# A change to a kernel

A Trainium2 kernel in raw Bass. Each change is traced through the code before it is run; then its result is given, and at the end why.

## The inputs

From the reference program:

~~~python
D_MODEL = 1024
BATCH = 1
SEQ = 512
DEPTH = 2
DA_HEADS = 4
DA_QK = 64
DA_V = 2 * DA_QK
DA_WIDTH = DA_HEADS * DA_V
ROPE_DIM = DA_QK // 4
ROPE_THETA = 500000.0
Q_BLOCK = 128
SC_WIDTH = 256
SC_CONV = 3
S5_WIDTH = 256
S5_GROUP = 16
S5_GROUPS = S5_WIDTH // S5_GROUP
S5_STATE = 64
M2_HEADS = 4
M2_HEAD_DIM = 64
M2_WIDTH = M2_HEADS * M2_HEAD_DIM
M2_GROUPS = 2
M2_STATE = 128
M2_CONV = 4
M2_CHUNK = 128
M2_XBC = M2_WIDTH + 2 * M2_GROUPS * M2_STATE
D_MIX = DA_WIDTH + SC_WIDTH + S5_WIDTH + M2_WIDTH
OFF_Q = 0
OFF_K = OFF_Q + DA_WIDTH
OFF_V = OFF_K + DA_WIDTH
OFF_SC = OFF_V + DA_WIDTH
OFF_S5 = OFF_SC + 3 * SC_WIDTH
OFF_M2Z = OFF_S5 + S5_WIDTH
OFF_M2XBC = OFF_M2Z + M2_WIDTH
OFF_M2DT = OFF_M2XBC + M2_XBC
D_PROJ = OFF_M2DT + M2_HEADS
D_FF = 2816
FFN_CONV = 3
EPS = 1e-6
kernel_name = "hybrid_parallel_heads_diffattn_shortconv_s5_ssd"
~~~

The reference program's inputs, by name, type and shape:

~~~text
x: float32 [1, 512, 1024]
ln1_g: float32 [2, 1024]
w_in: float32 [2, 1024, 3588]
qk_norm_g: float32 [2, 2, 64]
da_lambda: float32 [2, 4, 64]
subln_g: float32 [2, 128]
sc_conv_w: float32 [2, 3, 256]
s5_lam_re: float32 [2, 16, 64]
s5_lam_im: float32 [2, 16, 64]
s5_log_dt: float32 [2, 16]
s5_b_re: float32 [2, 16, 64, 16]
s5_b_im: float32 [2, 16, 64, 16]
s5_c_re: float32 [2, 16, 16, 64]
s5_c_im: float32 [2, 16, 16, 64]
s5_d: float32 [2, 256]
s5_w_glu: float32 [2, 256, 256]
s5_b_glu: float32 [2, 256]
m2_conv_w: float32 [2, 4, 768]
m2_conv_b: float32 [2, 768]
m2_dt_bias: float32 [2, 4]
m2_a_log: float32 [2, 4]
m2_d: float32 [2, 4]
m2_norm_g: float32 [2, 256]
w_out: float32 [2, 1280, 1024]
ln2_g: float32 [2, 1024]
ffn_w_gate: float32 [2, 1024, 2816]
ffn_w_up: float32 [2, 1024, 2816]
ffn_conv_w: float32 [2, 3, 2816]
ffn_w_down: float32 [2, 2816, 1024]
~~~

## The kernel

This version passes the check below. Parts that the changes do not touch are left out, as marked.

~~~python
from contextlib import ExitStack
import numpy as np
import concourse.bass as bass
from concourse import mybir
F32 = mybir.dt.float32
F32R = mybir.dt.float32r
BF16 = mybir.dt.bfloat16
ALU = mybir.AluOpType
ACT = mybir.ActivationFunctionType
AX = mybir.AxisListType.X
L = 2
D, T, P = 1024, 512, 128
KD = D // P
NQ = T // P
HEADS, QK = 4, 64
ROPE = 16
THETA = 500000.0
SJ, SH = 8, 32
M2H, M2P = 4, 64
FF, FHALF = 22, 11
MIXA, MIXB, MIXC, MIXD = 0, 4, 6, 8
# ... lines 22 to 27 left out
EPS = 1e-6
NIN = 28
FINE, COARSE = 32, 16
NT = FINE + COARSE
NEG = -1e30
INV2PI = float(np.float32(1 / (2 * np.pi)))
ROUND = float(1.5 * 2**23)
C1 = 6.28125
C2 = float(np.float32(np.round((2 * np.pi - C1) * 2**21) / 2**21))
# ... lines 37 to 43 stand in the diff
PARAMS, _o = {}, 0
for _name, _n in [("g1", KD), ("g2", KD), ("qkg", 2), ("subg", 1), ("oneml", 1), ("scw", 6),
                  ("s5d", 2), ("bglu", 2), ("m2w", 24), ("m2b", 6),
                  ("dtb", M2H), ("alog", M2H), ("m2d", 2), ("m2g", 2), ("ffw", 3 * FF), ("wdt", KD * M2H)]:
    PARAMS[_name] = (_o, _n)
# ... lines 49 to 59 stand in the diff
        def sb(name, shape, dt=F32, at=None):
            size = int(np.prod(shape[1:])) * (2 if dt == BF16 else 4)
            size = -(-size // 32) * 32
            off = arena_end[0] if at is None else at
            if at is None:
                arena_end[0] += size
            offsets[name] = off
            return nc.alloc_sbuf_tensor_at(name, list(shape), dt, offset=base + off)
        def sem(name):
            return ctx.enter_context(nc.semaphore(name))
        offsets = {}
# ... lines 71 to 73 left out
        xh = sb("xh", [P, KD, T], F32R)
        xl = sb("xl", [P, KD, T], F32R)
        mh = sb("mh", [P, FHALF, T], F32R)
        ml = sb("ml", [P, FHALF, T], F32R)
        raw = sb("raw", [P, 2, FHALF * P])
        wh = sb("wh", [P, 2, FHALF * P], F32R)
        wl = sb("wl", [P, 2, FHALF * P], F32R)
        qk = sb("qk", [P, 8, T])
# ... lines 82 to 87 left out
        G = sb("G", [P, 6, T])
        rbc = sb("rbc", [P, T])
        ssum = sb("ssum", [P, T])
        sA, sB, sC, sD = [sb(f"s5{n}", [P, T], at=offsets["mh"] + i * T * 4) for i, n in enumerate("abcd")]
        uswap = sb("uswap", [P, 2, T], at=offsets["mh"] + MIXC * T * 4)
        s5im2 = sb("s5i", [P, T], at=offsets["ml"] + MIXC * T * 4)
        sE, rotc, rots, s5t = [sb(f"s5{n}", [P, T], at=offsets["ml"] + i * T * 4) for i, n in enumerate("efgh")]
# ... lines 95 to 112 stand in the diff
        cf = sb("cf", [P, 2, SJ, SH])
        wglu = sb("wglu", [P, 2, 256])
        xds = sb("xds", [P, NQ - 1, M2H, M2P])
        s5im = sb("s5im", [P, T], at=offsets["xds"])
        imag = (s5im, s5im2)
        hst = sb("hst", [P, NQ - 1, M2H, M2P])
        rot = sb("rot", [P, L, 2, SJ, NT])
        rho_all = sb("rho_all", [P, L, SJ])
        permg = sb("permg", [P, 2, P])
        par_all = sb("par_all", [P, L, NPAR])
        cst = sb("cst", [P, NCONST])
        rotary = sb("rotary", [P, 2, T])
        cbf = sb("cbf", [P, 2, P], BF16)
# ... lines 126 to 128 left out
        mlam_all = sb("mlam_all", [P, L])
        soft = sb("soft", [P, 2, 8])
        assert arena_end[0] <= arena_bytes, (arena_end[0], arena_bytes)
        bank = [ctx.enter_context(nc.psum_tensor(f"bank{b}", [P, T], F32)) for b in range(8)]
# ... lines 133 to 139 stand in the diff
        dve_free = [sem(f"dve_free{b}") for b in range(8)]
        act_free = [sem(f"act_free{b}") for b in range(8)]
# ... lines 142 to 148 stand in the diff
        dve_own, pool_own = sem("dve_own"), sem("pool_own")
        par_ready, setup_exp, setup_exp_done, phase_ready, phase_sin = [
            sem(n) for n in ("par_ready", "setup_exp", "setup_exp_done", "phase_ready", "phase_sin")]
        xh_full, sq_full, sq_free, xk_ready, rms_ready = [
            sem(n) for n in ("xh_full", "sq_full", "sq_free", "xk_ready", "rms_ready")]
        wdt_ready, dt_ready, dt_abs, dt_exp, adt_ready = [
            sem(n) for n in ("wdt_ready", "dt_ready", "dt_abs", "dt_exp", "adt_ready")]
        conv_out, xbc_silu, decay_go, decay_exp, z_silu = [
            sem(n) for n in ("conv_out", "xbc_silu", "decay_go", "decay_exp", "z_silu")]
        xbt_ready, logs_ready, m2_exp, mix_ready, mix_read = [
            sem(n) for n in ("xbt_ready", "logs_ready", "m2_exp", "mix_ready", "mix_read")]
        yz_ready, m2sq_ready, m2_rms = sem("yz_ready"), sem("m2sq_ready"), sem("m2_rms")
        tab_full, tab_free, cf_ready, s5_scanned = sem("tab_full"), sem("tab_free"), sem("cf_ready"), sem("s5_scanned")
        u_swapped = sem("u_swapped")
        s5w_ready, s5w_read, s5im_ready, s5x_ready, s5x_read, s5_summed, y_ready, gelu_done, glu_full = [
            sem(n) for n in ("s5w_ready", "s5w_read", "s5im_ready", "s5x_ready", "s5x_read", "s5_summed",
                             "y_ready", "gelu_done", "glu_full")]
        em_full, em_high, mixed_ready = sem("em_full"), sem("em_high"), sem("mixed_ready")
        sqk_ready, qk_rms, qk_done, v_ready = [sem(n) for n in ("sqk_ready", "qk_rms", "qk_done", "v_ready")]
        exp_go, exp_done, probs_ready, probs_turned = [
            sem(n) for n in ("exp_go", "exp_done", "probs_ready", "probs_turned")]
# ... lines 170 to 175 left out
            def nth(s, k=1):
                at[s.num] = at.get(s.num, 0) + k
                return at[s.num]
# ... lines 179 to 194 left out
        UNITS = []
        for _l in range(L):
            UNITS += [(G_FIRST, _l, i) for i in range(2)] + [(G_IN, _l, i) for i in range(NIN - 2)]
            UNITS += [(G_OE, _l, i) for i in range(8)] + [(G_OL, _l, i) for i in range(8)]
            for _h in range(2):
                UNITS += [(G_GU, _l, _h * 2 * FHALF + i) for i in range(2 * FHALF)]
                UNITS += [(G_DN, _l, _h * 8 + i) for i in range(8)]
        COLS = [group[1] for group, _, _ in UNITS]
        def unit_bank(s):
            return s % 4 if 2 <= s <= 9 else s % 2
# ... lines 205 to 226 stand in the diff
            for i in range(KD):
                sp.wait_ge(resid, L * 4 * KD - KD + i + 1)
                sp.dma_start(A["out"][:, i, :], x[:, i, :]).then_inc(out_done, 16)
            sp.wait_ge(out_done, 16 * KD)
        @blk.gpsimd
        def _(pool):
            nth = counter()
            own, owned = chain(pool_own)
            tt = nc.gpsimd.tensor_tensor
            unit = iter(range(len(UNITS)))
            temp_free = []
            def low():
                g = next(unit)
                p, cols = g % 2, COLS[g]
# ... lines 241 to 245 left out
            def table(l, j):
# ... lines 247 to 250 left out
                shape = [P, COARSE, FINE]
                cc, sc = [rot[:, l, i, j, FINE:NT].unsqueeze(2).broadcast_to(shape) for i in range(2)]
# ... lines 253 to 267 left out
            def s5_imaginary(l, j):
                cs, sn = [t[:, :] for t in tab[j % 2]]
                pool.wait_ge(s5w_ready, nth(s5w_ready, 2))
                if j > 1:
                    pool.wait_ge(s5_summed, l * SJ + j - 1)
# ... lines 273 to 276 left out
                pool.wait_ge(s5w_read, l * SJ + j + 1)
                tt(im, im, s5t[:, :], ALU.add).then_inc(s5im_ready, 1)
                temp_free.append((s5im_ready, l * SJ + j + 1))
            def output_matrix(l):
# ... lines 281 to 286 left out
                own(tt(t[1], c_im, f_im, ALU.mult))
                tt(t[2], c_re, f_im, ALU.mult)
                own(tt(t[3], c_im, f_re, ALU.mult))
# ... lines 290 to 300 stand in the diff
                    if s == 11 or s == 15 or s >= 17 and s % 2:
                        s5_imaginary(l, 0 if s == 11 else (s - 13) // 2)
                s5_imaginary(l, SJ - 1)
                for _ in range(16 + 2 * (2 * FHALF + 8)):
                    low()
        @blk.tensor
        def _(pe):
            mm = nc.tensor.matmul
# ... lines 309 to 311 left out
            number = iter(range(len(UNITS)))
            def claim(b, freed, k=1):
                if b in free_at:
                    pe.wait_ge(*free_at[b])
# ... lines 316 to 322 stand in the diff
                pe.wait_ge(wh_full, g + 1)
                claim(b, out)
                parts = [range(K)] if ready is None else [range(K - 1), [K - 1]]
# ... lines 326 to 335 stand in the diff
                        within()
                    if part == 0:
                        pe.wait_ge(wl_full, g + 1)
                    for k in ks:
                        w = mm(bank[b][:, :], wl[:, p, k * P:(k + 1) * P], hi[:, k, :], start=False, stop=(k == K - 1))
                w.then_inc(unit_done, 1)
# ... lines 342 to 348 stand in the diff
            def dt_rows():
                pe.wait_ge(wdt_ready, nth(wdt_ready))
                claim(5, dve_free[5])
# ... lines 352 to 363 left out
            def s5_in(l, j):
                if j == 0:
                    pe.wait_ge(unit_out, unit_out_of(l, 1))
# ... lines 367 to 465 left out
            def scores(n):
# ... lines 467 to 478 left out
                for b in banks:
                    mm(bank[b][:, last], cbf[:, 0, :], cbf[:, 1, :], start=False, stop=True).then_inc(dve_bank[b], 1)
            def turn(n):
# ... lines 482 to 485 left out
                w.then_inc(act_bank[4], 1)
# ... lines 487 to 495 left out
                    w.then_inc(dve_bank[5], 1)
            def head_sum(b):
# ... lines 498 to 510 stand in the diff
                    if s == 11:
                        m2_apply(0)
                for s in range(2, NIN):
                    unit(unit_bank(s), KD, xh, xl, xbc_silu if 2 <= s <= 7 else unit_out,
                         within=lambda: beside(s - 1))
# ... lines 516 to 554 left out
                        s5_in(l, (s - 12) // 2)
                    if s >= 17 and s % 2:
# ... lines 557 to 562 stand in the diff
                pe.wait_ge(s5im_ready, nth(s5im_ready))
                s5_imag(SJ - 1)
# ... lines 565 to 596 left out
        def _(act):
            fn = nc.scalar.activation
# ... lines 599 to 604 stand in the diff
                    p, cols = g % 2, COLS[g]
                    act.wait_ge(raw_full[p], 16 * (g // 2 + 1))
                    if g >= 2:
                        act.wait_ge(wh_free, g - 1)
                    fn(wh[:, p, 0:cols], raw[:, p, 0:cols], ACT.Copy).then_inc(wh_full, 1)
            def norm_tile(l, k, gain, arrived=None):
# ... lines 611 to 621 stand in the diff
                fn(out, bank[b][:, :], ACT.Ln, scale=1.0 / n, bias=eps).then_inc(act_free[b], 1)
                act.wait_ge(act_free[b], logged(act_free[b]))
                fn(out, out, ACT.Exp, scale=-0.5).then_inc(done, 1)
            def ln_exp_tables():
                nc.scalar.preload_act_table_set("natural_log_exp_and_others")
            def rms():
                ln_exp_tables()
                act.wait_ge(act_bank[7], nth(act_bank[7]))
                rsqrt_mean(rbc[:, :], 7, D, rms_ready)
# ... lines 631 to 659 stand in the diff
                    fn(m2buf[h % 2][1], bank[4][:, :], ACT.Exp).then_inc(m2_exp, 1)
                def m2_square(i):
                    act.wait_ge(yz_ready, nth(yz_ready))
                    fn(xbc[:, 2 + i, :], xbc[:, i, :], ACT.Square).then_inc(m2sq_ready, 1)
                def qk_square(t):
                    act.wait_ge(unit_out, unit_out_of(l, 16 + t))
                    fn(G[:, 2, :], G[:, t % 2, :], ACT.Square).then_inc(sqk_ready, 1)
                def s5_copy(j):
                    for k, (out, b) in enumerate(((sD, 2), (sB, 3))):
                        act.wait_ge(s5_scanned, nth(s5_scanned))
                        if j and k == 0:
                            act.wait_ge(s5w_read, l * SJ + j)
                        fn(out[:, :], bank[b][:, :], ACT.Copy).then_inc(s5w_ready, 1)
                def gelu(i):
                    act.wait_ge(y_ready, nth(y_ready))
                    fn(u[:, i, :], u[:, i, :], ACT.Gelu_apprx_tanh).then_inc(gelu_done, 1)
                    ln_exp_tables()
                def v_copy(h):
                    act.wait_ge(act_bank[4], nth(act_bank[4]))
                    fn(v[:, :, h * P:(h + 1) * P], bank[4][:, :].rearrange("p (t c) -> p t c", t=NQ),
# ... lines 680 to 685 stand in the diff
                    if 3 <= s <= 8:
                        act.wait_ge(conv_out, nth(conv_out))
                        fn(xbc[:, s - 3, :], bank[unit_bank(s - 1)][:, :], ACT.Silu).then_inc(xbc_silu, 1)
                    if s == 7:
                        act.wait_ge(decay_go, nth(decay_go))
                        fn(s16[:, 6, :], s16[:, 6, :], ACT.Exp)
                        fn(s16[:, 7, :], s16[:, 5, :], ACT.Exp).then_inc(decay_exp, 1)
                    if 8 <= s <= 9:
                        act.wait_ge(unit_out, unit_out_of(l, s))
                        fn(z[:, s - 8, :], z[:, s - 8, :], ACT.Silu).then_inc(z_silu, 1)
# ... lines 696 to 779 left out
                def ffn_tile(i, first):
# ... lines 781 to 783 left out
                    fn(G[:, 1, :], G[:, 0, :], ACT.Silu).then_inc(g_silu, 1)
                    prep()
                    act.wait_ge(h_ready, nth(h_ready))
                    fn(mh[:, i, :], G[:, 3, :], ACT.Copy).then_inc(h_high, 1)
# ... lines 788 to 793 stand in the diff
                if l + 1 < L:
                    for k in range(KD):
                        norm_tile(l + 1, k, "g1")
# ... lines 797 to 800 left out
        def _(dve):
            nth = counter()
            own, owned = chain(dve_own)
            tt, ts, stt = nc.vector.tensor_tensor, nc.vector.tensor_scalar, nc.vector.scalar_tensor_tensor
            copy = nc.vector.tensor_copy
            MUL, ADD, SUB = ALU.mult, ALU.add, ALU.subtract
            outs, sums = counter(), counter()
            freed = counter()
            def flat(ap):
                return ap.rearrange("p a b -> p (a b)")
# ... lines 811 to 820 stand in the diff
            def scaled(out, b):
                dve.wait_ge(unit_done, nth(unit_done))
                tt(out, bank[b][:, :], rbc[:, :], MUL).then_inc(unit_out, 1)
# ... lines 824 to 833 left out
            def taps_in_bank(b, p, weights, bias):
# ... lines 835 to 838 left out
                stt(out, pad[:, p, 5 - n:5 - n + T], weights[0], out, MUL, ADD).then_inc(conv_out, 1)
            def emit_low(tile, buf):
                dve.wait_ge(em_high, nth(em_high))
                tt(ml[:, tile, :], buf, mh[:, tile, :].bitcast(F32), SUB).then_inc(mixed_ready, 1)
            def residual(o, p):
                dve.wait_ge(unit_done, nth(unit_done))
                tt(x[:, o, :], x[:, o, :], bank[p][:, :], ADD).then_inc(resid, 1)
# ... lines 846 to 852 left out
            def parameters(l):
                w = par_of(l, "wdt", 0, KD * M2H)
                copy(flat(wdth[:]), w)
# ... lines 856 to 861 stand in the diff
                dve.wait_ge(dve_bank[5], nth(dve_bank[5]))
                tt(G[0:M2H, 5, :], bank[5][0:M2H, :], rbc[0:M2H, :], MUL).then_inc(dve_free[5], 1)
# ... lines 864 to 866 left out
            def m2_dt(l):
# ... lines 868 to 874 left out
                stt(e, raw_dt, -1.0, a, MUL, ALU.max).then_inc(dt_abs, 1)
# ... lines 876 to 885 left out
            def m2_series():
                sq, q = s16[:, 9, :], small(2)
                dve.wait_ge(dve_own, owned())
# ... lines 889 to 891 left out
            def m2_steps():
                a, s, q = s16[:, 0, :], s16[:, 2, :], small(2)
                by_head = [P, NQ, M2H]
                dve.wait_ge(dve_own, owned())
                after(stt(q, q, 1.0, s, ADD, MUL))
                stt(a, q, 2.0, a, MUL, ADD).then_inc(dve_free[5], 1)
# ... lines 898 to 975 stand in the diff
                dve.wait_ge(tab_full, nth(tab_full))
                dve.wait_ge(dve_bank[2], nth(dve_bank[2]))
                dve.wait_ge(dve_bank[3], nth(dve_bank[3]))
                if l or j:
                    dve.wait_ge(s5x_ready, l * SJ + j)
# ... lines 981 to 983 left out
                dve.wait_ge(dve_own, owned() - 1)
                own(tt(re, re, sn, MUL))
                dve.wait_ge(dve_own, owned() - 1)
                own(tt(im, im, sn, MUL))
                dve.wait_ge(dve_own, owned() - 1)
                own(tt(re, c5, re, SUB))
                dve.wait_ge(dve_own, owned() - 1)
                own(tt(im, a5, im, ADD))
                decay = rho_all[:, l, j:j + 1].broadcast_to([P, T])
                dve.wait_ge(dve_own, owned() - 1)
                nc.vector.tensor_tensor_scan(re, decay, re, 0.0, MUL, ADD).then_inc(s5_scanned, 1)
                dve.wait_ge(dve_own, owned())
                nc.vector.tensor_tensor_scan(im, decay, im, 0.0, MUL, ADD).then_inc(s5_scanned, 1)
# ... lines 997 to 1100 left out
            def combine(l, n):
# ... lines 1102 to 1105 left out
                stt(G[:, 2 * s, 0:w], G[:, 2 * s, 0:w], soft[:, s, 4:5], G[:, 2 * s + 1, 0:w],
                    MUL, ADD).then_inc(probs_ready, 1)
            def head_out(l, h):
# ... lines 1109 to 1111 left out
                copy(ssum[:, :], bank[5][:, :]).then_inc(head_copied, 1)
            def head_emit(l, h):
                dve.wait_ge(onorm_done, nth(onorm_done))
                stt(ssum[:, :], ssum[:, :], par_of(l, "subg"), rbc[:, :], MUL, MUL).then_inc(em_full, 1)
                emit_low(MIXA + h, ssum[:, :])
            def ffn_tile(l, half, i):
                n = scaled(pad[:, 0, 4:4 + T], 0)
                w0 = half * FHALF * 3
                dve.wait_ge(unit_out, n)
                taps(G[:, 0, :], 0, [par_of(l, "ffw", i * 3 + (w0 + k)) for k in range(3)]).then_inc(g_ready, 1)
                n = scaled(G[:, 2, :], 1)
                dve.wait_ge(g_silu, nth(g_silu))
                dve.wait_ge(unit_out, n)
                tt(G[:, 3, :], G[:, 1, :], G[:, 2, :], MUL).then_inc(h_ready, 1)
# ... lines 1126 to 1148 stand in the diff
                    scaled(u[:, i, :], i)
                dt_scaled()
                for s in range(2, NIN):
                    if 2 <= s <= 7:
# ... lines 1153 to 1159 left out
                        dve.wait_ge(unit_out, n)
                        taps_in_bank(unit_bank(s), s % 2, [par_of(l, "m2w", 4 * (s - 2) + k) for k in range(4)],
# ... lines 1162 to 1167 stand in the diff
                        m2_weights()
                        m2_turned(0)
# ... lines 1170 to 1253 left out
                dve.wait_ge(mixed_ready, MIXED * (l + 1))
                finish_x(l, "g2")
# ... lines 1256 to 1267 stand in the diff
                        residual(o, o % 2)
def constants():
    c = np.zeros((P, NCONST), np.float32)
# ... lines 1271 to 1274 left out
    perm, cos, sin = np.zeros((P, P)), np.ones((P, T)), np.zeros((P, T))
    inv = (1.0 / (THETA ** (np.arange(0, ROPE, 2, dtype=np.float32) / ROPE))).astype(np.float32)
    ang = np.arange(T, dtype=np.float32)[:, None] * inv[None, :]
    half = ROPE // 2
    for b in range(2):
        for i in range(half):
            lo, hi = b * QK + i, b * QK + half + i
            perm[hi, lo], perm[lo, hi] = -1, 1
            cos[lo], cos[hi] = np.cos(ang[:, i]), np.cos(ang[:, i])
            sin[lo], sin[hi] = np.sin(ang[:, i]), np.sin(ang[:, i])
# ... lines 1285 to 1291 stand in the diff
        K = w.shape[1] // P if K is None else K
        w = w[:, first_k * P:(first_k + K) * P].reshape(L, K, P, -1, P)
        return np.ascontiguousarray(w.transpose(0, 3, 2, 1, 4)).reshape(L, -1, P, K * P)
# ... lines 1295 to 1305 left out
    par = np.zeros((P, L, NPAR), np.float32)
# ... lines 1307 to 1311 left out
    put("g1", tiled(inp["ln1_g"]))
# ... lines 1313 to 1318 left out
    def states(p):
        return p.reshape(L, SJ, P).transpose(0, 2, 1)
# ... lines 1321 to 1325 left out
    put("alog", inp["m2_a_log"][:, None, :])
    put("m2d", tiled(np.repeat(inp["m2_d"], M2P, axis=1)))
    put("m2g", tiled(inp["m2_norm_g"]))
# ... lines 1329 to 1341 stand in the diff
    for ci, (bn, cn) in enumerate((("s5_b_re", "s5_c_re"), ("s5_b_im", "s5_c_im"))):
        bb = inp[bn].reshape(L, 2, 4, 2, 64, 16)
        cc = inp[cn].reshape(L, SJ, 2, 16, 64)
# ... lines 1345 to 1347 left out
    bmat = bmat.transpose(0, 2, 3, 4, 5, 1, 6, 7).reshape(L, P, 2, 2 * P)
    bmat[:, :, 1] = np.roll(bmat[:, :, 1], P // 2, axis=1)
    bmat = bmat.reshape(L, P, 2 * 2 * P)
# ... lines 1351 to 1357 stand in the diff
    }
def kernel(**inputs):
# ... lines 1360 to 1364 left out
    A = {k[3:]: nc.dram_tensor(k, a.shape, mybir.dt.from_np(a.dtype), kind="ExternalInput").ap()
         for k, a in arrays.items()}
    A["out"] = nc.dram_tensor("out_x", (P, KD, T), F32, kind="ExternalOutput").ap()
# ... lines 1368 to 1370 left out
~~~

## The check

Each version is built for the chip and then run in the instruction-level simulator with its race detector on. The run must end, and the outputs must be finite and agree with the reference within bounds. A version can fail by a data race, a semaphore race, a deadlock, NaN or inf, wrong values, a read of memory that it has not written, or a refusal by the build. The simulator fills memory that was never written with NaN and refuses most reads of bytes that still belong to an earlier tile.

## Change 1, to the kernel above

~~~diff
--- before.py
+++ after.py
@@ -37,7 +37,7 @@
 C3 = float(np.float32(2 * np.pi - C1 - C2))
 PI_CAP = 3.1415925
 CONSTS, _o = {}, 0
-for _name, _n in [("ident", P), ("ones", P), ("tri", P), ("perm", P), ("block", P), ("cap", P), ("eps", 1)]:
+for _name, _n in [("ident", P), ("ones", P), ("tri", P), ("perm", P), ("block", P), ("cap", P)]:
     CONSTS[_name] = slice(_o, _o + _n)
     _o += _n
 NCONST = _o
@@ -49,11 +49,11 @@
     _o += _n
 NPAR = _o
 PRE, _o = {}, 0
-for _name, _n in [("dal", 4 * QK), ("lre", SJ), ("lim", SJ), ("ldt", SJ), ("linit", 1), ("steps", NT),
-                  ("mask", P)]:
+for _name, _n in [("dal", 4 * QK), ("linit", 1), ("mask", P)]:
     PRE[_name] = slice(_o, _o + _n)
     _o += _n
 NPRE = _o
+RATES = L * SJ
 def build(nc, A):
     with ExitStack() as ctx:
         arena_end = [0]
@@ -95,18 +95,27 @@
         ex = [sb(f"ex{i}", [P, T], at=offsets[n] + (FHALF - 1) * T * 4) for i, n in enumerate(("mh", "ml"))]
         tab = [(rotc, rots), (ssum, ex[1])]
         m2buf = [(G[:, 1], G[:, 2]), (G[:, 3], ex[0][:, :])]
-        pre_end = [offsets["mh"]]
+        pre_end = [offsets["ml"] + MIXB * T * 4]
         def early(name, shape, dt=F32):
             t = sb(name, shape, dt, at=pre_end[0])
             pre_end[0] += -(-int(np.prod(shape[1:])) * 4 // 32) * 32
             return t
         pre = early("pre", [P, L, NPRE])
-        ph0, kk0, lo0 = [early(n, [P, L * SJ, NT]) for n in ("phase", "turns", "phase_low")]
         lprod = early("lprod", [P, 2, QK])
         lam2 = early("lam2", [P, L, 2])
-        s8 = early("s8", [P, 16, L, SJ])
-        thh = early("thh", [P, L * SJ], F32R)
-        assert pre_end[0] <= offsets["ml"] + FHALF * T * 4
+        assert pre_end[0] <= offsets["ml"] + MIXC * T * 4
+        pre_end[0] = offsets["ml"] + MIXD * T * 4
+        ones0 = early("ones_first", [P, P])
+        phases = []
+        for l in range(L):
+            pre_end[0] = (offsets["mh"] + MIXB * T * 4, offsets["qk"])[l]
+            phases.append([early(f"{n}{l}", [P, SJ, NT]) for n in ("phase", "turns")])
+            pre_end[0] = (offsets["mh"] + MIXD * T * 4, offsets["qk"] + 2 * T * 4)[l]
+            phases[l].append(early(f"phase_low{l}", [P, SJ, NT]))
+        s8 = sb("s8", [P, 16, L, SJ])
+        thh = sb("thh", [P, L * SJ], F32R)
+        rates = sb("rates", [P, 3 * RATES + NT])
+        eps_all = sb("eps", [P, 1])
         bmat = sb("bmat", [P, 2, 2, P])
         cmat = sb("cmat", [P, L, 2, SJ * SH])
         factors = sb("factors", [P, 2, L, SJ])
@@ -133,7 +142,7 @@
         ident, ones, tri, perm, block1, cap = [
             cst[:, CONSTS[k]] for k in ("ident", "ones", "tri", "perm", "block", "cap")]
         cosT, sinT = rotary[:, 0, :], rotary[:, 1, :]
-        eps = cst[:, CONSTS["eps"]]
+        eps = eps_all[:, :]
         adt = s16[:, 3, :]
         dve_bank = [sem(f"dve_bank{b}") for b in range(8)]
         act_bank = [sem(f"act_bank{b}") for b in range(8)]
@@ -142,7 +151,9 @@
         unit_done, unit_out, resid = sem("unit_done"), sem("unit_out"), sem("resid")
         raw_full = [sem(f"raw_full{p}") for p in range(2)]
         wh_full, wh_free, wl_full = sem("wh_full"), sem("wh_free"), sem("wl_full")
-        x_loaded = [sem("x_loaded_first"), sem("x_loaded_last")]
+        x_loaded = [sem(f"x_loaded{k}") for k in range(KD)]
+        rates_loaded, lam_go, lam_exp, mask_ready = [sem(n) for n in ("rates_loaded", "lam_go", "lam_exp", "mask_ready")]
+        ones_ready, sq_summed = sem("ones_ready"), sem("sq_summed")
         pre_loaded, par_loaded, cst_loaded, late_loaded = [
             sem(n) for n in ("pre_loaded", "par_loaded", "cst_loaded", "late_loaded")]
         mats_full, out_done = sem("mats_full"), sem("out_done")
@@ -205,22 +216,33 @@
         blk = ctx.enter_context(nc.Block())
         @blk.sync
         def _(sp):
-            sp.dma_start(pre[:, :, :], A["pre"]).then_inc(pre_loaded, 16)
-            sp.dma_start(par_all[:, :, :], A["par"]).then_inc(par_loaded, 16)
-            sp.dma_start(cst[:, :], A["cst"]).then_inc(cst_loaded, 16)
-            for i in range(KD):
-                sp.dma_start(x[:, i, :], A["x"][:, i, :]).then_inc(x_loaded[i // (KD // 2)], 16)
-            for g, ((src, cols), l, i) in enumerate(UNITS):
+            def weights(g):
+                (src, cols), l, i = UNITS[g]
                 if g >= 2:
                     sp.wait_ge(wl_full, g - 1)
                 sp.dma_start(raw[:, g % 2, 0:cols], src[l, i]).then_inc(raw_full[g % 2], 16)
-                if g % (len(UNITS) // L) == 1:
+            sp.dma_start(rates[:, :], A["rates"]).then_inc(rates_loaded, 16)
+            sp.dma_start(par_all[:, :, :], A["par"]).then_inc(par_loaded, 16)
+            for i in range(KD):
+                sp.dma_start(x[:, i, :], A["x"][:, i, :]).then_inc(x_loaded[i], 16)
+                if i == 0:
+                    weights(0)
+            weights(1)
+            sp.dma_start(cst[:, :], A["cst"]).then_inc(cst_loaded, 16)
+            sp.dma_start(pre[:, :, :], A["pre"]).then_inc(pre_loaded, 16)
+            for g in range(2, len(UNITS)):
+                weights(g)
+                l, s = divmod(g, len(UNITS) // L)
+                if g == 2:
+                    sp.dma_start(rotary[:, :, :], A["rotary"]).then_inc(late_loaded, 16)
+                    sp.dma_start(cmat[:, :, :, :], A["cmat"]).then_inc(late_loaded, 16)
+                if s == 3:
                     if l:
                         sp.wait_ge(glu_full, 2 * l)
                     for dst, name in ((bmat, "bmat"), (wglu, "wglu")):
                         flat = "p a b c -> p (a b c)" if name != "wglu" else "p a b -> p (a b)"
                         sp.dma_start(dst[:].rearrange(flat), A[name][l]).then_inc(mats_full, 16)
-                if g % (len(UNITS) // L) == 5:
+                if s == 5:
                     sp.wait_ge(unit_out, unit_out_of(l, 1))
                     for to, of in ((0, P // 2), (P // 2, 0)):
                         sp.dma_start(uswap[to:to + P // 2, :, :], u[of:of + P // 2, :, :]).then_inc(u_swapped, 16)
@@ -290,11 +312,14 @@
                 pool.wait_ge(pool_own, owned())
                 tt(cf[:, 0], t[0], t[1], ALU.add)
                 tt(cf[:, 1], t[2], t[3], ALU.subtract).then_inc(cf_ready, 1)
+            nc.gpsimd.memset(ones0[:, :], 1.0)
+            nc.gpsimd.memset(eps_all[:, :], EPS).then_inc(ones_ready, 1)
             for l in range(L):
                 low()
                 for s in range(NIN - 1):
                     low()
                     if s == 3:
+                        pool.wait_ge(late_loaded, 32)
                         output_matrix(l)
                     if s in TABLE_AT:
                         table(l, TABLE_AT.index(s))
@@ -316,7 +341,7 @@
                 if freed is xbc_silu:
                     raised(unit_out)
                 free_at[b] = (freed, raised(freed, k))
-            def unit(b, K, hi, lo, out, ready=None, within=None):
+            def unit(b, K, hi, lo, out, ready=None, within=None, each=None):
                 g = next(number)
                 p = g % 2
                 assert b % 2 == p
@@ -326,10 +351,15 @@
                 for part, ks in enumerate(parts):
                     for k in ks:
                         if ready is not None:
+                            if each is not None:
+                                each(k)
                             pe.wait_ge(ready, nth(ready))
                         mm(bank[b][:, :], wh[:, p, k * P:(k + 1) * P], lo[:, k, :], start=(k == 0), stop=False)
-                    for k in ks:
-                        w = mm(bank[b][:, :], wh[:, p, k * P:(k + 1) * P], hi[:, k, :], start=False, stop=False)
+                        if ready is not None:
+                            w = mm(bank[b][:, :], wh[:, p, k * P:(k + 1) * P], hi[:, k, :], start=False, stop=False)
+                    if ready is None:
+                        for k in ks:
+                            w = mm(bank[b][:, :], wh[:, p, k * P:(k + 1) * P], hi[:, k, :], start=False, stop=False)
                     if ks[-1] == K - 1:
                         w.then_inc(wh_free, 1)
                     if within is not None:
@@ -342,7 +372,15 @@
             def units(n, K, hi, lo, out, ready=None):
                 for i in range(n):
                     unit(i % 2, K, hi, lo, out, ready if i == 0 else None)
+            def first_square(k):
+                if k == 0:
+                    pe.wait_ge(ones_ready, 1)
+                    claim(7, act_free[7])
+                pe.wait_ge(sq_full, nth(sq_full))
+                w = mm(bank[7][:, :], ones0[:, :], G[:, k % 2, :], start=(k == 0), stop=(k == KD - 1))
+                w.then_inc(*((sq_summed, 1) if k < KD - 1 else (act_bank[7], 1)))
             def rms_sum():
+                nth(sq_full, KD)
                 pe.wait_ge(sq_free, nth(sq_free, KD))
                 claim(7, act_free[7])
                 mm(bank[7][:, :], ones, ssum[:, :], start=True, stop=True).then_inc(act_bank[7], 1)
@@ -498,13 +536,17 @@
                 pe.wait_ge(osq_ready, nth(osq_ready))
                 claim(b, head_ln)
                 mm(bank[b][:, :], ones, pad[:, 0, 4:4 + T], start=True, stop=True).then_inc(act_bank[b], 1)
-            pe.wait_ge(par_ready, 1)
             early_hi, early_lo = mh[:, MIXB:MIXED, :], ml[:, MIXB:MIXED, :]
             for l in range(L):
-                unit(0, KD, xh, xl, unit_out, xk_ready)
-                rms_sum()
+                if l == 0:
+                    unit(0, KD, xh, xl, unit_out, xk_ready, each=first_square)
+                else:
+                    unit(0, KD, xh, xl, unit_out, xk_ready)
+                    rms_sum()
                 unit(1, KD, xh, xl, unit_out)
                 dt_rows()
+                if l == 0:
+                    pe.wait_ge(cst_loaded, 16)
                 def beside(s):
                     if s == 6:
                         m2_sums()
@@ -557,6 +599,7 @@
                         s5_out((s - 15) // 2)
                 beside(NIN - 1)
                 pe.wait_ge(qk_done, 8 * (l + 1))
+                pe.wait_ge(mask_ready, 1)
                 scores(0)
                 v_turn(l, 3)
                 s5_out(SJ - 1)
@@ -599,6 +642,8 @@
             nth = counter()
             unit = iter(range(len(UNITS)))
             normed = iter(range(KD * (2 * L)))
+            def flat(ap):
+                return ap.rearrange("p a b -> p (a b)")
             def prep(n=1):
                 for _ in range(n):
                     g = next(unit)
@@ -611,11 +656,14 @@
                 n, p = next(normed), k % 2
                 if arrived is None:
                     act.wait_ge(resid, nth(resid))
-                elif k % (KD // 2) == 0:
-                    act.wait_ge(*arrived[2 * k // KD])
+                else:
+                    act.wait_ge(arrived[k], 16)
                 fn(xh[:, k, :], x[:, k, :], ACT.Copy, scale=par_of(l, gain, k)).then_inc(xh_full, 1)
-                if n >= 2:
-                    act.wait_ge(sq_free, n - 1)
+                if arrived is None:
+                    if n - 1 > KD:
+                        act.wait_ge(sq_free, n - 1 - KD)
+                elif k >= 2:
+                    act.wait_ge(sq_summed, k - 1)
                 fn(G[:, p, :], x[:, k, :], ACT.Square).then_inc(sq_full, 1)
             logged = counter()
             def rsqrt_mean(out, b, n, done):
@@ -631,29 +679,27 @@
             def emit(tile, buf):
                 act.wait_ge(em_full, nth(em_full))
                 fn(mh[:, tile, :], buf, ACT.Copy).then_inc(em_high, 1)
+            ln_exp_tables()
             act.wait_ge(setup_exp, 1)
-            fn(s8[:, 0], s8[:, 0], ACT.Exp)
-            fn(lam2[:, :, :], lam2[:, :, :], ACT.Exp).then_inc(setup_exp_done, 1)
-            act.dma_start(rotary[:, :, :], A["rotary"]).then_inc(late_loaded, 16)
-            act.dma_start(cmat[:, :, :, :], A["cmat"]).then_inc(late_loaded, 16)
-            act.wait_ge(par_ready, 1)
-            x_in = [(x_loaded[i], 8 * KD) for i in range(2)]
-            norm_tile(0, 0, "g1", x_in)
-            prep()
-            norm_tile(0, 1, "g1", x_in)
-            prep()
-            for k in range(2, KD):
-                norm_tile(0, k, "g1", x_in)
-            act.wait_ge(phase_ready, 1)
-            for l in range(L):
-                fn(rot[:, l, 1].rearrange("p a b -> p (a b)"),
-                   ph0[:, l * SJ:(l + 1) * SJ, :].rearrange("p a b -> p (a b)"), ACT.Sin)
-            fn(kk0[:].rearrange("p a b -> p (a b)"), ph0[:].rearrange("p a b -> p (a b)"), ACT.Sin,
-               scale=0.5).then_inc(phase_sin, 1)
+            fn(s8[:, 0], s8[:, 0], ACT.Exp).then_inc(setup_exp_done, 1)
+            act.wait_ge(par_loaded, 16)
+            for k in range(KD):
+                norm_tile(0, k, "g1", x_loaded)
+                if k in (0, KD - 1):
+                    prep()
+            def phase_sines(l):
+                act.wait_ge(phase_ready, l + 1)
+                ph, half = [flat(t[:]) for t in phases[l][0:2]]
+                fn(flat(rot[:, l, 1]), ph, ACT.Sin)
+                fn(half, ph, ACT.Sin, scale=0.5).then_inc(phase_sin, 1)
             for l in range(L):
                 fn(s16[:, 8, 0:M2H], par_of(l, "alog", 0, M2H), ACT.Exp)
-                prep()
+                if l:
+                    prep()
                 rms()
+                if l == 0:
+                    phase_sines(0)
+                    prep()
                 def m2_head(h):
                     act.wait_ge(logs_ready, nth(logs_ready))
                     fn(m2buf[h % 2][0], m2buf[h % 2][0], ACT.Exp)
@@ -680,6 +726,9 @@
                        ACT.Copy).then_inc(v_ready, 1)
                 for s in range(1, NIN):
                     prep()
+                    if l == 0 and s == 5:
+                        act.wait_ge(lam_go, 1)
+                        fn(lam2[:, :, :], lam2[:, :, :], ACT.Exp).then_inc(lam_exp, 1)
                     if s == 2:
                         act.wait_ge(dt_abs, nth(dt_abs))
                         fn(s16[:, 1, :], s16[:, 1, :], ACT.Exp, scale=-1.0).then_inc(dt_exp, 1)
@@ -788,6 +837,8 @@
                 for half in range(2):
                     for i in range(FHALF):
                         ffn_tile(i, half == 0 and i == 0)
+                        if half == 0 and i == 7 and l + 1 < L:
+                            phase_sines(l + 1)
                     if half == 0:
                         prep(KD)
                 nth(resid, KD)
@@ -811,10 +862,13 @@
             def after(i):
                 own(i)
                 dve.wait_ge(dve_own, owned())
-            def norm_tile(l, k, gain, summed):
+            def low_tile(l, k, gain):
                 dve.wait_ge(xh_full, nth(xh_full))
                 stt(xl[:, k, :], x[:, k, :], par_of(l, gain, k), xh[:, k, :].bitcast(F32), MUL, SUB).then_inc(xk_ready, 1)
-                dve.wait_ge(sq_full, nth(sq_full))
+                nth(sq_full)
+            def norm_tile(l, k, gain, summed):
+                low_tile(l, k, gain)
+                dve.wait_ge(sq_full, nth(sq_full, 0))
                 if k:
                     dve.wait_ge(sq_free, summed - 1)
                 tt(ssum[:, :], ssum[:, :], G[:, k % 2, :], ADD).then_inc(sq_free, 1)
@@ -856,6 +910,7 @@
                 ts(par_of(l, "subg"), par_of(l, "subg"), par_of(l, "oneml"), None, MUL)
                 after(ts(par_of(l, "qkg"), par_of(l, "qkg"), QK ** -0.5, None, MUL))
                 tt(flat(wdtl[:]), w, flat(wdth[:]).bitcast(F32), SUB).then_inc(wdt_ready, 1)
+            def turn_matrices(l):
                 for i in range(2):
                     ts(permg[:, i, :], perm, par_of(l, "qkg", i), None, MUL)
             def dt_scaled():
@@ -898,78 +953,86 @@
                 dve.wait_ge(dve_free[5], freed(dve_free[5]))
                 stt(adt.rearrange("p (a b) -> p a b", a=NQ), a.rearrange("p (a b) -> p a b", a=NQ), -1.0,
                     s16[:, 8, 0:M2H].unsqueeze(1).broadcast_to(by_head), MUL, MUL).then_inc(adt_ready, 1)
-            def reduced(ph, extra, k):
-                if extra is not None:
-                    after(tt(k, ph, extra, ADD))
-                after(ts(k, ph if extra is None else k, INV2PI, ROUND, MUL, ADD))
-                after(ts(k, k, ROUND, None, SUB))
-                for c in (C1, C2, C3):
-                    after(stt(ph, k, -c, ph, MUL, ADD))
-                if extra is not None:
-                    after(tt(ph, ph, extra, ADD))
-            dt, r, F, _, th, thl, nre, nim, m2, inv, a, b, c, d, k = [s8[:, i] for i in range(15)]
-            lre, lim = pre[:, :, PRE["lre"]], pre[:, :, PRE["lim"]]
-            ph, kk, lo = [flat(t[:]) for t in (ph0, kk0, lo0)]
+            dt, r, F, _, th, thl, nre, nim, m2, inv, a, b, c, d, k8 = [s8[:, i] for i in range(15)]
+            lre, lim, ldt = [rates[:, i * RATES:(i + 1) * RATES].rearrange("p (l j) -> p l j", l=L) for i in range(3)]
             def s5_angles():
-                copy(dt, pre[:, :, PRE["ldt"]])
-                for l in range(L):
-                    dal = pre[:, l, PRE["dal"]].rearrange("p (a b c) -> p a b c", a=2, b=2)
-                    after(tt(lprod[:, :, :], dal[:, :, 0, :], dal[:, :, 1, :], MUL))
-                    w = nc.vector.tensor_reduce(lam2[:, l, :], lprod[:, :, :], AX, ADD)
-                    after(w) if l + 1 < L else w.then_inc(setup_exp, 1)
+                own(copy(dt, ldt))
+                dve.wait_ge(dve_own, owned())
+                copy(dt, dt).then_inc(setup_exp, 1)
                 tt(m2, lre, lre, MUL)
                 after(tt(a, lim, lim, MUL))
                 after(tt(m2, m2, a, ADD))
                 own(nc.vector.reciprocal(inv, m2))
                 dve.wait_ge(setup_exp_done, 1)
-                tt(th, lim, dt, MUL)
                 tt(r, lre, dt, MUL)
+                after(tt(th, lim, dt, MUL))
+                after(ts(k8, th, INV2PI, ROUND, MUL, ADD))
+                after(ts(k8, k8, ROUND, None, SUB))
+                for cc in (C1, C2, C3):
+                    after(stt(th, k8, -cc, th, MUL, ADD))
+                after(copy(thh[:, :], flat(th)))
+                own(tt(flat(thl), flat(th), thh[:, :].bitcast(F32), SUB))
+            def s5_phases(l, part):
+                ph, kk, lo = [flat(t[:]) for t in phases[l]]
+                shape, js = [P, SJ, NT], slice(l * SJ, (l + 1) * SJ)
+                st3 = rates[:, 3 * RATES:3 * RATES + NT].unsqueeze(1).broadcast_to(shape)
+                dve.wait_ge(dve_own, owned())
+                if part == 0:
+                    own(tt(phases[l][0][:], thh[:, js].bitcast(F32).unsqueeze(2).broadcast_to(shape), st3, MUL))
+                if part == 1:
+                    own(tt(phases[l][2][:], flat(thl)[:, js].unsqueeze(2).broadcast_to(shape), st3, MUL))
+                if part == 2:
+                    own(tt(kk, ph, lo, ADD))
+                if part == 3:
+                    own(ts(kk, kk, INV2PI, ROUND, MUL, ADD))
+                if part == 4:
+                    own(ts(kk, kk, ROUND, None, SUB))
+                if 5 <= part <= 7:
+                    own(stt(ph, kk, -(C1, C2, C3)[part - 5], ph, MUL, ADD))
+                if part == 8:
+                    after(tt(ph, ph, lo, ADD))
+                    ts(ph, ph, PI_CAP, -PI_CAP, ALU.min, ALU.max).then_inc(phase_ready, 1)
+            def s5_decay():
+                after(ts(r, r, -100.0, 1.0 / 1024, ALU.max, MUL))
+                after(ts(F, r, 1.0 / 5, 1.0, MUL, ADD))
+                for n in (4, 3, 2):
+                    after(tt(F, F, r, MUL))
+                    after(ts(F, F, 1.0 / n, 1.0, MUL, ADD))
+                after(tt(F, F, r, MUL))
+                for _ in range(10):
+                    after(stt(F, F, 2.0, F, ADD, MUL))
+                own(ts(rho_all[:, :, :], F, 1.0, None, ADD))
+            def s5_values(l):
+                _, kk, lo = phases[l]
+                dve.wait_ge(dve_own, owned())
+                dve.wait_ge(phase_sin, l + 1)
+                after(tt(flat(lo[:]), flat(kk[:]), flat(kk[:]), MUL))
+                after(ts(rot[:, l, 0], lo[:], -2.0, 1.0, MUL, ADD))
+                N, M, A_, B_, C_, D_ = [t[:, l] for t in (nre, nim, a, b, c, d)]
+                tt(N, F[:, l], rot[:, l, 0, :, 1], MUL)
+                after(stt(M, F[:, l], 1.0, rot[:, l, 1, :, 1], ADD, MUL))
+                after(stt(N, lo[:, :, 1], -2.0, N, MUL, ADD))
+                tt(A_, N, lre[:, l], MUL)
+                tt(B_, M, lim[:, l], MUL)
+                tt(C_, M, lre[:, l], MUL)
+                after(tt(D_, N, lim[:, l], MUL))
+                tt(A_, A_, B_, ADD)
+                after(tt(C_, D_, C_, SUB))
+                tt(factors[:, 0, l], A_, inv[:, l], MUL)
+                own(tt(factors[:, 1, l], C_, inv[:, l], MUL))
+            def lambdas():
+                dve.wait_ge(pre_loaded, 16)
+                copy(cbf[:, 1, :], pre[:, 0, PRE["mask"]]).then_inc(mask_ready, 1)
+                for l in range(L):
+                    dal = pre[:, l, PRE["dal"]].rearrange("p (a b c) -> p a b c", a=2, b=2)
+                    after(tt(lprod[:, :, :], dal[:, :, 0, :], dal[:, :, 1, :], MUL))
+                    w = nc.vector.tensor_reduce(lam2[:, l, :], lprod[:, :, :], AX, ADD)
+                    after(w) if l + 1 < L else w.then_inc(lam_go, 1)
+            def lambda_factors():
+                dve.wait_ge(late_loaded, 32)
+                dve.wait_ge(lam_exp, 1)
                 after(tt(mlam_all[:, :], lam2[:, :, 1], lam2[:, :, 0], SUB))
-                after(tt(mlam_all[:, :], mlam_all[:, :], pre[:, :, PRE["linit"]].rearrange("p a b -> p (a b)"), SUB))
-                reduced(th, None, k)
-            def s5_phases():
-                th_flat = th.rearrange("p a b -> p (a b)")
-                thl_flat = thl.rearrange("p a b -> p (a b)")
-                after(copy(thh[:, :], th_flat))
-                after(tt(thl_flat, th_flat, thh[:, :].bitcast(F32), SUB))
-                shape = [P, L * SJ, NT]
-                st3 = pre[:, 0, PRE["steps"]].unsqueeze(1).broadcast_to(shape)
-                tt(ph0[:, :, :], thh[:, :].bitcast(F32).unsqueeze(2).broadcast_to(shape), st3, MUL)
-                after(tt(lo0[:, :, :], thl_flat.unsqueeze(2).broadcast_to(shape), st3, MUL))
-                reduced(ph, lo, kk)
-                ts(ph, ph, PI_CAP, -PI_CAP, ALU.min, ALU.max).then_inc(phase_ready, 1)
-            def s5_decay(part):
-                if part == 0:
-                    after(ts(r, r, -100.0, 1.0 / 1024, ALU.max, MUL))
-                    after(ts(F, r, 1.0 / 5, 1.0, MUL, ADD))
-                    for n in (4, 3, 2):
-                        after(tt(F, F, r, MUL))
-                        after(ts(F, F, 1.0 / n, 1.0, MUL, ADD))
-                    own(tt(F, F, r, MUL))
-                elif part <= 5:
-                    for _ in range(2):
-                        dve.wait_ge(dve_own, owned())
-                        own(stt(F, F, 2.0, F, ADD, MUL))
-            def s5_values():
-                dve.wait_ge(dve_own, owned())
-                ts(rho_all[:, :, :], F, 1.0, None, ADD)
-                after(tt(lo, kk, kk, MUL))
-                lo4 = lo0[:].rearrange("p (l j) n -> p l j n", l=L)
-                for l in range(L):
-                    w = ts(rot[:, l, 0], lo4[:, l], -2.0, 1.0, MUL, ADD)
-                after(w)
-                tt(nre, F, rot[:, :, 0, :, 1], MUL)
-                after(stt(nim, F, 1.0, rot[:, :, 1, :, 1], ADD, MUL))
-                after(stt(nre, lo4[:, :, :, 1], -2.0, nre, MUL, ADD))
-                tt(a, nre, lre, MUL)
-                tt(b, nim, lim, MUL)
-                tt(c, nim, lre, MUL)
-                after(tt(d, nre, lim, MUL))
-                tt(a, a, b, ADD)
-                after(tt(c, d, c, SUB))
-                tt(factors[:, 0], a, inv, MUL)
-                after(tt(factors[:, 1], c, inv, MUL))
-                dve.wait_ge(late_loaded, 32)
+                own(tt(mlam_all[:, :], mlam_all[:, :], pre[:, :, PRE["linit"]].rearrange("p a b -> p (a b)"), SUB))
             a5, c5, e5 = [t[:, :] for t in (sA, sC, sE)]
             def s5_scan(l, j):
                 cs, sn = [t[:, :] for t in tab[j % 2]]
@@ -1126,23 +1189,18 @@
                 dve.wait_ge(h_high, nth(h_high))
                 tt(ml[:, i, :], G[:, 3, :], mh[:, i, :].bitcast(F32), SUB).then_inc(hid_ready, 1)
             own(nc.vector.memset(pad[:, :, :], 0.0))
-            dve.wait_ge(pre_loaded, 16)
+            dve.wait_ge(rates_loaded, 16)
             s5_angles()
-            dve.wait_ge(cst_loaded, 16)
-            copy(cbf[:, 0, :], ident)
-            copy(cbf[:, 1, :], pre[:, 0, PRE["mask"]])
             dve.wait_ge(par_loaded, 16)
             parameters(0)
-            nc.vector.memset(ssum[:, :], 0.0).then_inc(par_ready, 1)
-            dve.wait_ge(par_ready, 1)
             for k in range(KD):
-                if k % (KD // 2) == 0:
-                    dve.wait_ge(x_loaded[2 * k // KD], 8 * KD)
-                norm_tile(0, k, "g1", sums(sq_free))
-                s5_decay(k)
-            s5_phases()
-            dve.wait_ge(phase_sin, 1)
-            s5_values()
+                low_tile(0, k, "g1")
+                if k:
+                    s5_phases(0, k - 1)
+            s5_phases(0, 7)
+            s5_phases(0, 8)
+            s5_decay()
+            s5_values(0)
             for l in range(L):
                 dve.wait_ge(rms_ready, 2 * l + 1)
                 for i in range(2):
@@ -1162,6 +1220,13 @@
                                      par_of(l, "m2b", s - 2))
                     if s == 4:
                         m2_steps()
+                    if l == 0 and s == 3:
+                        dve.wait_ge(cst_loaded, 16)
+                        turn_matrices(0)
+                        copy(cbf[:, 0, :], ident)
+                        lambdas()
+                    if l == 0 and s == 9:
+                        lambda_factors()
                     if s == 6:
                         m2_sums()
                     if s == 7:
@@ -1256,12 +1321,19 @@
                 dve.wait_ge(rms_ready, 2 * l + 2)
                 for i in range(FHALF):
                     ffn_tile(l, 0, i)
+                    if l + 1 < L:
+                        if 1 <= i <= 5:
+                            for part in range(2 * i - 2, min(2 * i, 9)):
+                                s5_phases(l + 1, part)
+                        if i == 8:
+                            s5_values(l + 1)
                 for o in range(KD):
                     residual(o, o % 2)
                 for i in range(FHALF):
                     ffn_tile(l, 1, i)
                 if l + 1 < L:
                     parameters(l + 1)
+                    turn_matrices(l + 1)
                     finish_x(l + 1, "g1")
                 else:
                     for o in range(KD):
@@ -1285,7 +1357,6 @@
     c[:, CONSTS["perm"]] = perm
     c[:, CONSTS["block"]] = r[:, None] // QK == r[None, :] // QK
     c[:, CONSTS["cap"]] = np.where(r[None, :] >= r[:, None], 0.0, NEG)
-    c[:, CONSTS["eps"]] = EPS
     return c, np.stack([cos, sin], axis=1).astype(np.float32)
 def layout(inp):
     def units(w, first_k=0, K=None):
@@ -1329,13 +1400,14 @@
     put("ffw", inp["ffn_conv_w"].reshape(L, 3, FF, P).transpose(0, 3, 2, 1).reshape(L, P, 3 * FF))
     put("wdt", w[:, :, dt:].reshape(L, KD, P, M2H).transpose(0, 2, 1, 3).reshape(L, P, KD * M2H))
     pre = np.zeros((P, L, NPRE), np.float32)
-    pre[:, :, PRE["lre"]] = states(inp["s5_lam_re"]).transpose(1, 0, 2)
-    pre[:, :, PRE["lim"]] = states(inp["s5_lam_im"]).transpose(1, 0, 2)
-    pre[:, :, PRE["ldt"]] = states(np.repeat(inp["s5_log_dt"], 64, axis=1)).transpose(1, 0, 2)
+    rates = np.zeros((P, 3 * RATES + NT), np.float32)
+    rates[:, :RATES] = states(inp["s5_lam_re"]).transpose(1, 0, 2).reshape(P, RATES)
+    rates[:, RATES:2 * RATES] = states(inp["s5_lam_im"]).transpose(1, 0, 2).reshape(P, RATES)
+    rates[:, 2 * RATES:3 * RATES] = states(np.repeat(inp["s5_log_dt"], 64, axis=1)).transpose(1, 0, 2).reshape(P, RATES)
+    rates[:, 3 * RATES:] = np.concatenate([np.arange(FINE), FINE * np.arange(COARSE)])
     pre[:, :, PRE["dal"]] = inp["da_lambda"].reshape(1, L, 4 * QK)
     pre[:, :, PRE["linit"]] = init.reshape(1, L, 1)
     pre[:, :, PRE["mask"]] = np.where(np.arange(P)[None, :] <= np.arange(P)[:, None], 0.0, NEG)[:, None]
-    pre[:, :, PRE["steps"]] = np.concatenate([np.arange(FINE), FINE * np.arange(COARSE)])
     constant, rotary = constants()
     bmat = np.zeros((L, 2, 4, 2, 16, 2, 2, 64), np.float32)
     cmat = np.zeros((L, 2, 64, 2, SJ, 2, 16), np.float32)
@@ -1351,7 +1423,7 @@
     cmat = np.ascontiguousarray(cmat.reshape(L, P, 2, SJ * SH).transpose(1, 0, 2, 3))
     wglu = inp["s5_w_glu"].reshape(L, 2, P, 256).transpose(0, 2, 1, 3).reshape(L, P, 512)
     return {
-        "x": inp["x"].reshape(T, KD, P).transpose(2, 1, 0), "par": par, "pre": pre, "cst": constant, "rotary": rotary,
+        "x": inp["x"].reshape(T, KD, P).transpose(2, 1, 0), "par": par, "pre": pre, "rates": rates, "cst": constant, "rotary": rotary,
         "w_first": w_first, "w_in": np.ascontiguousarray(w_in[:, 2:]),
         "w_oe": units(inp["w_out"], HEADS, KEARLY), "w_ol": units(inp["w_out"], 0, HEADS),
         "w_gu": gu, "w_dn": dn, "bmat": bmat, "cmat": cmat, "wglu": wglu,
~~~

### Trace

1. The hunks in order.
 - CONSTS loses "eps"; PRE keeps dal, linit and mask; RATES = 16.
 - SBUF: pre, lprod and lam2 move to ml tiles 4-5, ones0 to ml tile 8. Phase buffers become per layer: mh tiles 4, 5, 8 for layer 0, qk tiles 0-2 for layer 1. s8, thh, rates and eps get own space.
 - Semaphores: x_loaded per tile; rates_loaded, lam_go, lam_exp, mask_ready, ones_ready, sq_summed.
 - SP: new DMA order; rotary and cmat at g == 2, bmat and wglu at s == 3.
 - Pool: two memsets, and a wait on late_loaded.
 - PE: hi matmuls interleaved with lo; first_square accumulates in bank 7; waits on cst_loaded and mask_ready.
 - ACT: norm waits, phase_sines, lam2 Exp.
 - DVE: low_tile split off, S5 setup split by layer, lambdas moved.
 - Host layout: rates array added, steps and eps gone.

2. Do the new overlays collide? NPRE = 256+1+128 = 385, so pre takes 3080 bytes, padded to 3104; lprod 512, lam2 32: 3648 of the 4096 allowed by the MIXC assert. Each phase buffer is 8*48*4 = 1536; two make 3072 from mh tile 4, ending below tile 6 where uswap starts. phase_low0 sits in mh tile 8, clear of ex[0] at tile 10. sA-sD and sE/rotc/rots/s5t hold tiles 0-3, s5im2 ml tile 6. The printed overlays are disjoint while live.

3. Permanent growth: s8 1024, thh 64, rates 96*4 = 384, eps 32, less 32 from cst: 1472 bytes. The total cannot be formed, since several sb lines are left out.

4. Does the first unit deadlock? SP issues rates, par, x0, weights(0), x1..x7, weights(1), cst, pre; none waits, as g < 2. ACT preloads, waits setup_exp (DVE, after rates_loaded), par_loaded, then norm_tile 0, then prep for unit 0. PE passes wh_full 1. For k=0, `each` waits ones_ready 1 and sq_full 1, issues the bank 7 matmul (start), raises sq_summed to 1, then waits xk_ready 1. ACT k=2 waits sq_summed 1: the matmul that read G[:,0] has finished. k=7 waits sq_summed 6, raised at PE k=5. PE's wl matmuls for ks 0..6 need wl_full 1, which Pool makes from raw and wh of unit 0. The last k=7 needs sq_full 8 and xk_ready 8, both reachable. ACT preps unit 1 after norm_tile 7. The chain advances.

5. Accumulation: bank 0 gets start at the k=0 lo matmul only, and bank 7 start at its own k=0. The Trainium skill's PSUM page says first_mm clears bits only in the bank it writes, so interleaving two banks keeps both sums. The sum of eight ones0 products equals the earlier ones product of ssum.

6. Who writes eps before rsqrt_mean reads it? `memset(eps_all[:, :], EPS).then_inc(ones_ready, 1)`. PE waits it at k=0, and its k=7 matmul raises act_bank[7], which ACT awaits in rms. ones0 is the Pool memset just before; each core starts its share of the second after its share of the first, and completion takes all eight cores. Covered.

7. Counters after the first norm no longer raises sq_free. ACT: n=8 and 9 have n-1 = 7, 8, not above 8; n=10 waits sq_free 1, matching G[:,0] reuse. DVE: sums starts at 0; k=0 gives summed 1, k=1 waits 1. PE: `nth(sq_free, KD)` gives 8 at the second norm. sq_full on DVE: low_tile counts 8 first, norm_tile then counts 9, and `nth(sq_full, 0)` returns 9. All agree. The initial ssum memset goes, with par_ready; the first accumulator use is now finish_x, whose lines are left out, and it already served later norms where ssum had been reused.

8. par_ready removal: ACT reads g1 and alog after par_loaded. PE gets wdt by wdt_ready. x reaches DVE through ACT's x_loaded[k] wait and xh_full. permg and cbf now come at DVE s == 3; PE reads the mask after mask_ready, and cbf ident is copied before that signal.

9. cst: DVE waits at s == 3, ahead of m2_sums at s == 6. PE waits after dt_rows, whose matmuls follow wdt_ready; the body of dt_rows is left out. ACT's former eps reading is gone.

10. S5 setup values. dt is copied, owned, recopied with setup_exp; ACT's Exp raises setup_exp_done before r and th use it. The th reduction keeps C1, C2, C3. Layer 0 parts: k=1..7 run parts 0..6, then 7 and 8; each starts with a dve_own wait. Part 8 raises phase_ready 1. ACT does rms first, then phase_sines(0): its rms needs only PE's k=7, while DVE waits phase_sin 1. No cycle. s5_decay does 10 squaring steps, as 5*2 before. s5_values takes F[:, l] and lo[:, :, 1], both of shape [128, 8]; steps[1] = 1.

11. Layer 1: FFN i=1..4 give parts 0..7, i=5 gives part 8 (range(8, 9)). phase_ready is 2. ACT waits for it after tile 7; DVE waits phase_sin 2 after its tile 8, which follows. ACT does not need DVE's post-tile work to reach that point. qk is past its attention reads by then, through rms_ready 4-style ordering (2l+2 = 2) behind the output units. rot and factors for layer 1 are written before unit_out of layer 1; Pool's own waits in table are left out, though tab reuses ml and ssum, so a layer-specific wait is needed there anyway.

12. Lambdas: DVE s == 3 waits pre_loaded and raises lam_go; ACT at s == 5 exponentiates and raises lam_exp; DVE s == 9 subtracts. ACT's waits up to s == 5 concern conv_out that DVE gives at or before s == 4. ml tiles 4-5 are due for DVE's emit_low of the short convolution, later in DVE order, so pre is dead by then. The Pool temporaries t of output_matrix lie on left-out lines.

13. Loads: late_loaded reaches 32 from two DMAs issued after weights(2), needing only wl_full 1; Pool waits 32 at s == 3. Every waiter takes the full total. bmat for layer 1 still waits glu_full 2.

14. Weighing: no printed line opens a race, cycle or unwritten read. The riskiest new access is G reuse under the eight bank 7 matmuls, closed by `act.wait_ge(sq_summed, k - 1)`. Residual risk lies in the space total and left-out Pool lines. The forecast is a pass.

Verdict before the run: it passes the check (chance of passing: 80 in 100).

### Result

The version passed the check. It also gave the right result on a Trainium2 chip.

## Why change 1 passed

A near version deadlocked:

~~~text
DeadlockException: Deadlock detected!
simulate(): machine quiescent with 20 timeline(s) still parked — deadlock:
  Core 0: PE is stuck at I-2537 (EventSemaphore, just before kernel.py:516): mask_ready (Sem15
~~~

From that version to this one:

~~~diff
--- before.py
+++ after.py
@@ -686,5 +686,5 @@
             for k in range(KD):
                 norm_tile(0, k, "g1", x_loaded)
-                if k == 0:
+                if k in (0, KD - 1):
                     prep()
             def phase_sines(l):
@@ -695,8 +695,10 @@
             for l in range(L):
                 fn(s16[:, 8, 0:M2H], par_of(l, "alog", 0, M2H), ACT.Exp)
-                prep()
+                if l:
+                    prep()
+                rms()
                 if l == 0:
                     phase_sines(0)
-                rms()
+                    prep()
                 def m2_head(h):
                     act.wait_ge(logs_ready, nth(logs_ready))
@@ -1021,5 +1023,5 @@
             def lambdas():
                 dve.wait_ge(pre_loaded, 16)
-                copy(cbf[:, 1, :], pre[:, 0, PRE["mask"]])
+                copy(cbf[:, 1, :], pre[:, 0, PRE["mask"]]).then_inc(mask_ready, 1)
                 for l in range(L):
                     dal = pre[:, l, PRE["dal"]].rearrange("p (a b c) -> p a b c", a=2, b=2)
@@ -1028,4 +1030,5 @@
                     after(w) if l + 1 < L else w.then_inc(lam_go, 1)
             def lambda_factors():
+                dve.wait_ge(late_loaded, 32)
                 dve.wait_ge(lam_exp, 1)
                 after(tt(mlam_all[:, :], lam2[:, :, 1], lam2[:, :, 0], SUB))
~~~

The new PE wait `pe.wait_ge(mask_ready, 1)` stands in front of `scores(0)`, whose matmuls read `cbf[:, 0, :]` and `cbf[:, 1, :]`. The printed code has one producer for that semaphore, in `lambdas()`: `copy(cbf[:, 1, :], pre[:, 0, PRE["mask"]]).then_inc(mask_ready, 1)`. DVE reaches it once, at layer 0 and `s == 3`, after `dve.wait_ge(pre_loaded, 16)`; SP issues that `pre` load before `weights(2)`. One increment serves both layers, since each PE wait asks for at least 1 and nothing printed clears it.

In the near version the same copy has no `.then_inc`. The message names the wait itself: "PE is stuck at I-2537 (EventSemaphore, just before kernel.py:516): mask_ready". The semaphore stays at 0, PE never issues the scores, and the other timelines stay parked. The two ACT hunks and the added `late_loaded` wait also differ, but none of them increments `mask_ready`.

The deciding rule comes from the code and the message: a wait needs an increment on some path that runs. The first-norm chain also holds: `act.wait_ge(sq_summed, k - 1)` keeps ACT from overwriting `G[:, k % 2, :]` before the matmul of two tiles earlier has read it. Removing that line was not run.

The trace in hindsight. The forecast was right. Step 8 touches the deciding place, "PE reads the mask after mask_ready", but does not quote the increment that the near version lacked. Steps 4 and 7 correctly close the first norm's chain and counters.

Step 11 is loose twice. "rms_ready 4-style ordering" is a wrong label: the printed wait for layer 0 is `rms_ready` 2, as the step's own "(2l+2 = 2)" gives. "ACT does not need DVE's post-tile work to reach that point" holds for `s5_values` after tile 8, but not for the phase parts: ACT's tile 7 waits for `h_ready`, which DVE raises after parts 0 to 8, placed behind tiles 1 to 5. No cycle follows, as those parts wait for nothing from `phase_sin`. Step 12 names only `conv_out` among ACT's waits before its `s == 5` Exp; the printed loop also waits for `dt_abs` at `s == 2`, and `prep()` waits for `raw_full` and `wh_free`.

Steps 7, 9, 11 and 12 lean partly on left-out lines. The result settles the space total of step 3 and the overlay doubts for this run.

To carry over. When a change adds a semaphore wait for data whose copy has moved to another point, find the exact instruction that carries the increment and check that it runs as often as the waits' values need.
